# A change to a kernel

A Trainium2 kernel in Tile. Each change is traced through the code before it is run; then its result is given, and at the end why.

## The reference

~~~python
import jax, jax.numpy as jnp
from jax import lax
import numpy as np
D_MODEL = 1024
BATCH = 1
SEQ = 2048
DEPTH = 1
CHUNK = 64
HEAD_DIM = 64
N_HEADS_A = 8
N_HEADS_B = 8
D_A = N_HEADS_A * HEAD_DIM
D_B = N_HEADS_B * HEAD_DIM
D_MIX = D_A + D_B
N_LEFT_CHUNKS = 8
BAND_CHUNKS = N_LEFT_CHUNKS + 1
REL_CLIP = 128
Q_BLOCK = 128
D_FF = 2816
CONV_WIDTH = 3
LN_EPS = 1e-5
DEEPNORM_ALPHA = (2.0 * DEPTH) ** 0.25
DEEPNORM_BETA = (8.0 * DEPTH) ** -0.25
PROJ_COLS = 3 * D_A + N_HEADS_A + 3 * D_B
SPLITS = (D_A, 2 * D_A, 3 * D_A, 3 * D_A + N_HEADS_A,
          3 * D_A + N_HEADS_A + D_B, 3 * D_A + N_HEADS_A + 2 * D_B)
kernel_name = "hymba_style_fox_chunkband_convffn_deepnorm"
def layer_norm(x, g, b):
    xf = x.astype(jnp.float32)
    mu = jnp.mean(xf, axis=-1, keepdims=True)
    var = jnp.mean(jnp.square(xf - mu), axis=-1, keepdims=True)
    y = (xf - mu) * lax.rsqrt(var + LN_EPS)
    return (y * g.astype(jnp.float32) + b.astype(jnp.float32)).astype(x.dtype)
def split_heads(t, n_heads):
    b, s, _ = t.shape
    return t.reshape(b, s, n_heads, HEAD_DIM).transpose(0, 2, 1, 3)
def forgetting_attention(q, k, v, log_f):
    b, h, s, d = q.shape
    n_blk = s // Q_BLOCK
    cum = jnp.cumsum(log_f.astype(jnp.float32), axis=-1)
    q_blocks = q.reshape(b, h, n_blk, Q_BLOCK, d).transpose(2, 0, 1, 3, 4)
    c_blocks = cum.reshape(b, h, n_blk, Q_BLOCK).transpose(2, 0, 1, 3)
    starts = jnp.arange(n_blk, dtype=jnp.int32) * Q_BLOCK
    k_pos = jnp.arange(s, dtype=jnp.int32)
    scale = d ** -0.5
    def one_block(args):
        qb, cb, start = args
        logits = jnp.einsum('bhqd,bhkd->bhqk', qb, k).astype(jnp.float32) * scale
        logits = logits + cb[..., :, None] - cum[..., None, :]
        q_pos = start + jnp.arange(Q_BLOCK, dtype=jnp.int32)
        causal = k_pos[None, :] <= q_pos[:, None]
        logits = jnp.where(causal, logits, -jnp.inf)
        p = jax.nn.softmax(logits, axis=-1)
        return jnp.einsum('bhqk,bhkd->bhqd', p.astype(v.dtype), v)
    out = lax.map(one_block, (q_blocks, c_blocks, starts))
    return out.transpose(1, 2, 0, 3, 4).reshape(b, h, s, d)
def chunked_band_attention(q, k, v, rel_bias):
    b, h, s, d = q.shape
    n_c = s // CHUNK
    band = BAND_CHUNKS * CHUNK
    qc = q.reshape(b, h, n_c, CHUNK, d)
    pad = ((0, 0), (0, 0), (N_LEFT_CHUNKS, 0), (0, 0), (0, 0))
    kp = jnp.pad(k.reshape(b, h, n_c, CHUNK, d), pad)
    vp = jnp.pad(v.reshape(b, h, n_c, CHUNK, d), pad)
    band_idx = np.arange(n_c)[:, None] + np.arange(BAND_CHUNKS)[None, :]
    k_band = kp[:, :, band_idx].reshape(b, h, n_c, band, d)
    v_band = vp[:, :, band_idx].reshape(b, h, n_c, band, d)
    dist = (N_LEFT_CHUNKS * CHUNK + np.arange(CHUNK)[:, None]) - np.arange(band)[None, :]
    rel_idx = np.clip(dist, -REL_CLIP, REL_CLIP) + REL_CLIP
    bias = rel_bias.astype(jnp.float32)[:, rel_idx]
    valid = (np.arange(n_c)[:, None] + np.arange(band)[None, :] // CHUNK) >= N_LEFT_CHUNKS
    logits = jnp.einsum('bhcqd,bhckd->bhcqk', qc, k_band).astype(jnp.float32) * (d ** -0.5)
    logits = logits + bias[None, :, None, :, :]
    logits = jnp.where(valid[None, None, :, None, :], logits, -jnp.inf)
    p = jax.nn.softmax(logits, axis=-1)
    out = jnp.einsum('bhcqk,bhckd->bhcqd', p.astype(v.dtype), v_band)
    return out.reshape(b, h, s, d)
def token_mixer(x, w_in, b_forget, rel_bias, w_out):
    b, s, _ = x.shape
    proj = x @ w_in
    q_a, k_a, v_a, f_a, q_b, k_b, v_b = jnp.split(proj, SPLITS, axis=-1)
    log_f = jax.nn.log_sigmoid((f_a + b_forget).astype(jnp.float32)).transpose(0, 2, 1)
    y_a = forgetting_attention(split_heads(q_a, N_HEADS_A), split_heads(k_a, N_HEADS_A),
                               split_heads(v_a, N_HEADS_A), log_f)
    y_b = chunked_band_attention(split_heads(q_b, N_HEADS_B), split_heads(k_b, N_HEADS_B),
                                 split_heads(v_b, N_HEADS_B), rel_bias)
    y = jnp.concatenate([y_a, y_b], axis=1)
    y = y.transpose(0, 2, 1, 3).reshape(b, s, D_MIX)
    return y @ w_out
def conv_ffn(x, w_up, conv_w, conv_b, w_down):
    s = x.shape[1]
    u = x @ w_up
    u_pad = jnp.pad(u, ((0, 0), (CONV_WIDTH - 1, 0), (0, 0)))
    u = sum(u_pad[:, j:j + s, :] * conv_w[j] for j in range(CONV_WIDTH)) + conv_b
    value, gate = jnp.split(u, 2, axis=-1)
    return (value * jax.nn.gelu(gate)) @ w_down
def setup_inputs(seed: int = 0) -> dict:
    key = jax.random.key(seed)
    ks = jax.random.split(key, 16)
    f32 = jnp.float32
    x = jax.random.normal(ks[0], (BATCH, SEQ, D_MODEL), f32)
    col_scale = np.ones((PROJ_COLS,), np.float32)
    col_scale[2 * D_A:3 * D_A] = DEEPNORM_BETA
    col_scale[SPLITS[5]:] = DEEPNORM_BETA
    w_in = jax.random.normal(ks[1], (DEPTH, D_MODEL, PROJ_COLS), f32) * (D_MODEL ** -0.5) * jnp.asarray(col_scale)
    b_forget = jax.random.uniform(ks[2], (DEPTH, N_HEADS_A), f32, 2.0, 5.0)
    rel_bias = jax.random.normal(ks[3], (DEPTH, N_HEADS_B, 2 * REL_CLIP + 1), f32) * 0.5
    w_out = jax.random.normal(ks[4], (DEPTH, D_MIX, D_MODEL), f32) * (D_MIX ** -0.5) * DEEPNORM_BETA
    ln1_g = 1.0 + 0.05 * jax.random.normal(ks[5], (DEPTH, D_MODEL), f32)
    ln1_b = 0.02 * jax.random.normal(ks[6], (DEPTH, D_MODEL), f32)
    w_up = jax.random.normal(ks[7], (DEPTH, D_MODEL, 2 * D_FF), f32) * (D_MODEL ** -0.5)
    conv_w = jax.random.normal(ks[8], (DEPTH, CONV_WIDTH, 2 * D_FF), f32) * (CONV_WIDTH ** -0.5)
    conv_b = 0.02 * jax.random.normal(ks[9], (DEPTH, 2 * D_FF), f32)
    w_down = jax.random.normal(ks[10], (DEPTH, D_FF, D_MODEL), f32) * (D_FF ** -0.5) * DEEPNORM_BETA
    ln2_g = 1.0 + 0.05 * jax.random.normal(ks[11], (DEPTH, D_MODEL), f32)
    ln2_b = 0.02 * jax.random.normal(ks[12], (DEPTH, D_MODEL), f32)
    return {"x": x, "w_in": w_in, "b_forget": b_forget, "rel_bias": rel_bias, "w_out": w_out,
            "ln1_g": ln1_g, "ln1_b": ln1_b, "w_up": w_up, "conv_w": conv_w, "conv_b": conv_b,
            "w_down": w_down, "ln2_g": ln2_g, "ln2_b": ln2_b}
def reference(x, w_in, b_forget, rel_bias, w_out, ln1_g, ln1_b, w_up, conv_w, conv_b,
              w_down, ln2_g, ln2_b):
    for l in range(DEPTH):
        mix = token_mixer(x, w_in[l], b_forget[l], rel_bias[l], w_out[l])
        x = layer_norm(DEEPNORM_ALPHA * x + mix, ln1_g[l], ln1_b[l])
        ffn = conv_ffn(x, w_up[l], conv_w[l], conv_b[l], w_down[l])
        x = layer_norm(DEEPNORM_ALPHA * x + ffn, ln2_g[l], ln2_b[l])
    return x
_drawn_inputs = setup_inputs
def setup_inputs(seed=0):
    import zlib
    import numpy as np
    out = dict(_drawn_inputs(seed))
    spreads = {}
    factors = {'rel_bias': 7.119, 'conv_b': 6.395, 'ln2_b': 2.892}
    for name, (base, spread) in spreads.items():
        noise = np.random.default_rng([zlib.crc32(name.encode()), seed]).standard_normal(out[name].shape)
        drawn = base * np.exp(spread * noise) if base else spread * noise
        out[name] = __import__('jax').numpy.asarray(drawn.astype(out[name].dtype))
    for name, factor in factors.items():
        out[name] = (out[name] * factor).astype(out[name].dtype)
    return out
~~~

## The kernel

This version passes the check below. Parts that the changes do not touch are left out, as marked.

~~~python
import collections
import itertools
from contextlib import ExitStack
import concourse.bass as bass
import concourse.tile as tile
from concourse import mybir
from concourse._compat import with_exitstack
from concourse.masks import make_identity
F32 = mybir.dt.float32
F32R = mybir.dt.float32r
BF16 = mybir.dt.bfloat16
AF = mybir.ActivationFunctionType
ALU = mybir.AluOpType
AX = mybir.AxisListType
PSUM = bass.MemoryType.PSUM
DRAM = bass.MemoryType.DRAM
P = 128
S = 2048
D = 1024
KT = D // P
HD = 64
NP = 8
CH = 512
HS = S // 2
NCH = S // CH
TQ = CH // P
D_FF = 2816
NF = D_FF // P
BAND = 640
MROW = 96
ALPHA = 2.0 ** 0.25
EPS = 1e-5
SCALE = HD ** -0.5
# ... lines 34 to 48 stand in the diff
ADD, SUB = ALU.add, ALU.subtract
DOWN = {
    1: ((0, 0), (1, 1), ADD, (0, 0), (1, 1), ADD, ((1, 1, ADD), (0, 0, ADD))),
    2: ((1, 0), (1, 1), ADD, (0, 0), None, None, ((1, 0, ADD), (1, 1, SUB))),
    3: ((0, 0), None, None, (0, 1), (1, 1), SUB, ((0, 1, ADD), (1, 1, ADD))),
    4: ((1, 1), None, None, (1, 0), (0, 0), SUB, ((0, 0, ADD), (1, 0, ADD))),
# ... lines 55 to 71 left out
GELUS = 2
# ... lines 73 to 75 left out
def f32(ap):
    return ap.bitcast(F32)
# ... lines 78 to 96 left out
):
    nc = tc.nc
    def tl(pool, shape, dt, tag, bufs=None):
        return pool.tile(shape, dt, tag=tag, name=tag, bufs=bufs)
    consts = ctx.enter_context(tc.tile_pool(name="consts", bufs=1))
    dram = ctx.enter_context(tc.tile_pool(name="dram", bufs=1, space=DRAM))
# ... lines 103 to 127 left out
    for s in range(2):
# ... lines 129 to 133 left out
        ones_s.append(r)
# ... lines 135 to 137 left out
    nc.gpsimd.affine_select(
        out=sel_f, in_=sel_f, compare_op=ALU.is_ge, fill=0.0,
        base=1, pattern=[[2, 2], [0, HD]], channel_multiplier=-1,
    )
    nc.gpsimd.affine_select(
        out=sel_f, in_=sel_f, compare_op=ALU.is_ge, fill=0.0,
        base=0, pattern=[[-2, 2], [0, HD]], channel_multiplier=1,
    )
    nc.vector.tensor_copy(sel, sel_f)
    qh_d = tl(dram, [NP, P, S], F32, "qh_d")
    ql_d = tl(dram, [NP, P, S], F32, "ql_d")
    kh_d = tl(dram, [NP, P, S], F32, "kh_d")
    kl_d = tl(dram, [NP, P, S], F32, "kl_d")
    v_d = tl(dram, [2 * NP, P, S // P, P], F32, "v_d")
# ... lines 152 to 159 stand in the diff
    halo = tl(consts, [P, 2, NF, 2], F32, "halo")
    cw = tl(consts, [P, 2, NF, 4], F32, "cw")
    nc.sync.dma_start(cw, conv)
    def split(hi, lo, src, hi_eng, lo_eng):
        if hi_eng is nc.scalar:
            nc.scalar.activation(hi, src, AF.Copy)
        else:
            hi_eng.tensor_copy(hi, src)
        lo_eng.tensor_tensor(lo, src, f32(hi), op=ALU.subtract)
    def mm3(acc, wh, wl, mh, ml, first, last):
        nc.tensor.matmul(acc, wh, mh, start=first, stop=False)
        nc.tensor.matmul(acc, wh, ml, start=False, stop=False)
        nc.tensor.matmul(acc, wl, mh, start=False, stop=last)
    class Slots:
        def __init__(self):
            self.now, self.free, self.held = 0, [], {}
        def add(self, pool, n):
            self.free += [(0, (pool, f"slot{i}")) for i in range(n)]
        def get(self, dt=F32):
            self.now += 1
            pool, tag = slot = self.free.pop(0)[1]
            tile = tl(pool, [P, CH], dt, tag)
            self.held[id(tile)] = slot, tile
            return tile
        def put(self, *tiles, delay=0):
            self.free += [(self.now + delay, self.held.pop(id(t))[0]) for t in tiles]
            self.free.sort(key=lambda x: x[0])
    class Banks:
        def __init__(self):
            self.pools, self.n = [], 0
        def add(self, pool, n):
            self.pools += [pool] * n
            self.n = 0
        def get(self):
            self.n += 1
            return tl(self.pools[(self.n - 1) % len(self.pools)], [P, CH], F32, "acc")
    class Choice:
        def __init__(self):
            self.dve = self.pool = 0.0
# ... lines 199 to 215 left out
    def load_weights(src, mem):
        raws = [mem.get() for _ in range(2)]
        for n in range(2):
            half = f32(raws[n]).rearrange("p (k m) -> p k m", m=P)
            nc.sync.dma_start(half, src[:, KT // 2 * n : KT // 2 * (n + 1)])
        return raws
    def split_weights(raws, mem):
        ws = []
        for raw in raws:
            ws.append((mem.get(F32R), mem.get(F32R)))
            split(*ws[-1], f32(raw), nc.scalar, nc.gpsimd)
            mem.put(raw)
        return ws
    def weights(src, mem):
        return split_weights(load_weights(src, mem), mem)
    def part(ws, k):
        ks = slice(k % (KT // 2) * P, (k % (KT // 2) + 1) * P)
        return [w[:, ks] for w in ws[k // (KT // 2)]]
# ... lines 234 to 270 stand in the diff
            nc.vector.tensor_scalar(u, e, 1.0, None, op0=ALU.add)
            nc.scalar.activation(l, u, AF.Ln)
            nc.vector.scalar_tensor_tensor(e, u, -1.0, e, op0=ALU.add, op1=ALU.subtract)
            nc.vector.reciprocal(u, u)
            nc.vector.tensor_mul(e, e, u)
            nc.vector.tensor_sub(l, l, e)
            nc.vector.tensor_scalar(z, z, 0.0, None, op0=ALU.min)
            before = state.get("cum", 0.0)
            nc.vector.tensor_tensor_scan(u, l, z, before, op0=ALU.add, op1=ALU.subtract)
            end = tl(consts, [8, 1], F32, f"cum_end{c % 2}")
            nc.vector.tensor_copy(end, u[:, CH - 1 : CH])
            state["cum"] = end
            ch, cl = e.bitcast(F32R), l.bitcast(F32R)
# ... lines 284 to 354 stand in the diff
            KB.append(t)
        QB = []
        for n in range(2):
            t = tl(cst, [P, CH], F32R, f"qb{n}")
# ... lines 359 to 364 stand in the diff
            nonlocal loads
            h = 2 * p + s
            hs = slice(HD * s, HD * s + HD)
            ks = slice(cc * CH, (cc + 1) * CH)
            kb = KB[loads % len(KB)]
            loads += 1
            ka = tl(kv, [P, CH], F32R, "ka")
            vv = tl(kv, [P, TQ, P], F32R, "vv")
            nc.sync.dma_start(f32(kb[0:HD]), kh_d[p, hs, ks])
            if p < 4:
                nc.sync.dma_start(f32(kb[HD : HD + 2]), cum_d[h, :, ks])
            else:
                nc.gpsimd.memset(f32(kb[HD : HD + 2]), 0.0)
            nc.sync.dma_start(f32(ka[0:HD]), kh_d[p, hs, ks])
            nc.sync.dma_start(f32(ka[HD:P]), kl_d[p, hs, ks])
            nc.sync.dma_start(f32(vv), v_d[h, :, TQ * cc : TQ * cc + TQ, :])
            head["k", cc] = ka, kb, vv
        def load_bias(head, h):
            bq = tl(sm, [P, BAND], F32, "bq", 1)
            bt = tl(sm, [P, 2 * P], F32, "bt", 2)
            b0 = tl(sm, [P, 1], F32, "b0", 2)
# ... lines 386 to 388 left out
            nc.vector.tensor_scalar(bq, bq, b0, None, op0=ALU.subtract)
# ... lines 390 to 394 left out
        def maxima(p, s, c, head, qs):
# ... lines 396 to 398 left out
            cs = slice(c * CH, (c + 1) * CH)
# ... lines 400 to 409 left out
            for t in range(TQ):
# ... lines 411 to 418 left out
                for g, (cc, k0, k1) in enumerate(pieces):
# ... lines 420 to 422 left out
                    sc = tl(ps_s, [P, CH], F32, "sc")
# ... lines 424 to 444 left out
        def logits(p, s, c, head, qs, acc, n, j):
# ... lines 446 to 465 left out
            st = tl(ps_t, [P, CH], F32, "st")
# ... lines 467 to 483 left out
        def join(s, y, yt):
            hs = slice(HD * s, HD * s + HD)
            sw = tl(yp, [P, CH], F32, "sw", 1)
            nc.scalar.activation(sw[hs], y[HD - HD * s : P - HD * s], AF.Copy)
            nc.vector.tensor_tensor(yt[hs], y[hs], sw[hs], op=ALU.add)
        def finish(p, c, sums):
            ss = tl(ps_s, [P, CH], F32, "sc")
            for s in range(2):
                sh = tl(yp, [P, CH], F32R, "sum_h")
                sl = tl(yp, [P, CH], F32R, "sum_l")
                split(sh, sl, sums[s], nc.scalar, nc.vector)
                nc.tensor.matmul(ss[:2], ones_s[s], sh, start=s == 0, stop=False)
                nc.tensor.matmul(ss[:2], ones_s[s], sl, start=False, stop=s == 1)
            row = tl(yp, [2, CH], F32, "row", 1)
            nc.scalar.activation(row, ss[:2], AF.Copy)
            nc.sync.dma_start(sum_d[p, c], row)
            rc = tl(sm, [P, 2, TQ], F32, "rc", 2)
            nc.sync.dma_start(rc, sum_d[p, c].rearrange("s (p i) -> p s i", p=P))
            rh = tl(sm, [P, 2, TQ], F32R, "rh", 2)
            rl = tl(sm, [P, 2, TQ], F32R, "rl", 2)
            nc.vector.reciprocal(rc, rc)
            split(rh, rl, rc, nc.vector, nc.vector)
            nc.sync.dma_start(rec_d[p, c, :, 0].rearrange("s (p i) -> p s i", p=P), f32(rh))
            nc.sync.dma_start(rec_d[p, c, :, 1].rearrange("s (p i) -> p s i", p=P), f32(rl))
        def scale(p, c, yt):
            rr = tl(yp, [4, CH], F32R, "row", 1)
            nc.sync.dma_start(f32(rr), rec_d[p, c].rearrange("s l t -> (s l) t"))
# ... lines 511 to 522 stand in the diff
        sums = {}
        later = []
        now = 0
        def start(n):
            if n == len(work):
                return None, None, iter(())
            p, s, c = work[n]
            ready(p)
            if c == chunks[0]:
# ... lines 532 to 539 left out
        def run_later(until):
            while later and later[0][0] <= until:
                later.pop(0)[1]()
        def defer(lag, fn):
            later.append((now + lag, fn))
            later.sort(key=lambda x: x[0])
        def weigh(y, v, ph, pl, w, first, last):
            nc.tensor.matmul(y[:, w], v, ph, start=first, stop=False)
# ... lines 548 to 554 stand in the diff
                defer(LAG_S, lambda: finish(p, c, (sums[p, c], acc)))
                defer(LAG_R, lambda: scale(p, c, yts[p, c]))
        hd, qs, ahead = start(0)
        run_all(ahead)
        for i, (p, s, c) in enumerate(work):
            nhd, nqs, ahead = start(i + 1)
            if p < 4 or c == 0:
# ... lines 562 to 568 stand in the diff
                c1 = work[i + 1][2]
                pieces = TQ * (c1 + 1 if work[i + 1][0] < 4 else min(2, c1 + 1))
            done = 0
            for n, j in enumerate(order):
                run_later(now)
                tile_of = logits(p, s, c, hd, qs, acc, n, j)
                last = n == len(order) - 1
                defer(LAG_P, lambda y=y, t=tile_of, n=n, last=last: weigh(y, *t, n == 0, last))
                if last:
                    defer(LAG_P, lambda p=p, s=s, c=c, y=y, acc=acc: close(p, s, c, y, acc))
                while done * len(order) < pieces * (n + 1):
                    next(ahead, None)
                    done += 1
                now += 1
                yield UNIT
            run_all(ahead)
            hd, qs = nhd, nqs
        while later:
            now += 1
            run_later(now)
    class Step:
        def __init__(self, load, prepare, multiply, slots, time):
            self.load, self.prepare, self.multiply = load, prepare, multiply
            self.slots, self.time = slots, time
    def out_steps(c, mem, zp, banks, state, done):
        cs = slice(c * CH, (c + 1) * CH)
        ys, before = [], []
        def turn(m, z0):
            z, stt = state["z"], state["stt"]
            zt = f32(z0)
            tps = banks.get()
            for t in range(TQ):
                nc.tensor.transpose(tps[:, t * P : t * P + P], zt[:, t * P : t * P + P], ident)
            mem.put(z0)
            j, d = m // 4, m % 4 * P
            for t in range(TQ):
                nc.scalar.activation(f32(z[t][j])[:, d : d + P], tps[:, t * P : t * P + P], AF.Copy)
                if m % 4 == 3:
                    nc.vector.bn_stats(stt[:, t, j], f32(z[t][j]))
        def product_step(m):
            ws = []
# ... lines 610 to 622 stand in the diff
                    state["stt"] = tl(zp, [P, TQ, 2, 6], F32, "bn", 2)
                acc = banks.get()
                for k in range(KT):
                    mm3(acc, *part(ws, k), *ys[k], k == 0, k == KT - 1)
                    yield 0.65
                    if before and k == TURN:
                        turn(*before.pop())
                        yield 0.4
                mem.put(*sum(ws, ()))
                z0 = mem.get()
                zt = f32(z0)
                nc.sync.dma_start(zt, xT[:, m, cs])
                nc.vector.scalar_tensor_tensor(zt, zt, ALPHA, acc, op0=ALU.mult, op1=ALU.add)
                before.append((m, z0))
                if m == KT - 1:
                    mem.put(*sum(ys, ()))
                    turn(*before.pop())
                    yield 0.4
                    done()
            return Step(load, prepare, multiply, 3 if m else 19, 5.4)
        return [product_step(m) for m in range(KT)]
    def scale_add(z, scale, bias, eng):
        if eng is nc.vector:
            nc.vector.scalar_tensor_tensor(z, z, scale, bias, op0=ALU.mult, op1=ALU.add)
# ... lines 647 to 649 left out
    def out_norm(c, mem, zp, banks, sink, gains, state):
        z = state["z"]
        mv = tl(zp, [P, TQ, 2], F32, "mv", 2)
        sd = tl(zp, [P, TQ], F32, "sd", 2)
        for t in range(TQ):
            nc.vector.bn_aggr(mv[:, t], state["stt"][:, t])
        nc.scalar.activation(sd, mv[:, :, 1], AF.Sqrt, bias=eps_t)
        nc.vector.reciprocal(sd, sd)
        for t in range(TQ):
            for j in range(2):
                zj = f32(z[t][j])
                nc.vector.scalar_tensor_tensor(zj, zj, mv[:, t, 0:1], f32(gains[j]), op0=ALU.subtract, op1=ALU.mult)
                scale_add(zj, sd[:, t : t + 1], f32(gains[2 + j]), nc.gpsimd if j else nc.vector)
                r0 = c * CH + t * P
                nc.sync.dma_start(x1_d[r0 : r0 + P, CH * j : CH * j + CH], zj)
            yield YT
        for k in range(KT):
            tps = banks.get()
            for t in range(TQ):
                zk = f32(z[t][k // 4])[:, k % 4 * P : k % 4 * P + P]
                nc.tensor.transpose(tps[:, t * P : t * P + P], zk, ident)
            z0 = mem.get()
            zt = f32(z0)
            nc.scalar.activation(zt, tps, AF.Copy)
            sink(k, zt)
            mem.put(z0)
            if k % 4 == 3:
                mem.put(*(z[t][k // 4] for t in range(TQ)))
            yield YK
    def convolve(v, src, s, f, before):
        w0, w1, w2, cb = (cw[:, s, f, n : n + 1] for n in range(4))
        nc.scalar.activation(v, src, AF.Identity, bias=cb, scale=w2)
        nc.vector.scalar_tensor_tensor(v[:, 1:], src[:, : CH - 1], w1, v[:, 1:], op0=ALU.mult, op1=ALU.add)
        nc.vector.scalar_tensor_tensor(v[:, 2:], src[:, : CH - 2], w0, v[:, 2:], op0=ALU.mult, op1=ALU.add)
        if before is not None:
            nc.vector.scalar_tensor_tensor(v[:, 0:2], before, w0, v[:, 0:2], op0=ALU.mult, op1=ALU.add)
            nc.vector.scalar_tensor_tensor(v[:, 0:1], before[:, 1:2], w1, v[:, 0:1], op0=ALU.mult, op1=ALU.add)
    def gate(f, c, value, g, mem):
        nc.scalar.activation(f32(g), f32(g), AF.Gelu_apprx_tanh)
# ... lines 689 to 715 stand in the diff
            self.loaded = self.prepared = 0
        def ahead(self, i):
            steps = self.steps
            while self.loaded < min(len(steps), i + AHEAD_L + 1):
                need = steps[self.loaded].slots
# ... lines 721 to 724 left out
            while self.prepared < min(self.loaded, i + AHEAD_P + 1):
                steps[self.prepared].prepare()
                self.prepared += 1
        def run(self):
            for i, step in enumerate(self.steps):
                self.ahead(i)
                choice.tick(step.time)
                run_all(step.multiply() or ())
                if self.chores:
                    self.chores.popleft()()
            while self.chores:
                self.chores.popleft()()
    def nothing():
        pass
    def ffn_up2(ca, fs, mem, banks):
        HK = KT // 2
        xs = {}
        before, steps = [], []
        def subtract(o, x, y):
# ... lines 744 to 763 left out
        def half(src):
            return src.rearrange("p (k m) -> p k m", m=P)
        def outputs(f, r):
            choice.spend(7.7)
            c = [[f32(r[2 * i + j]) for j in range(2)] for i in range(2)]
            for q in range(2):
                vs = []
# ... lines 771 to 779 left out
        def block_steps(f):
# ... lines 781 to 798 left out
            def product_step(n):
# ... lines 800 to 806 left out
                def prepare():
                    src = operand[n]()
# ... lines 809 to 811 left out
                def multiply():
                    acc = banks.get()
                    for k in range(HK):
                        ks = slice(P * k, P * k + P)
# ... lines 816 to 832 left out
    def ffn_down2(ca, mem, zp, banks, gains, later, end):
        HF = NF // 2
        h, w, zs, accs = {}, {}, {}, {}
        done = set()
# ... lines 837 to 842 left out
        def combine(u, v, op, eng):
            src, tmp = f32(u), []
            if v is not None:
                tmp = [mem.get()]
                src = f32(tmp[0])
                choice.engine().tensor_tensor(src, f32(u), f32(v), op=op)
            hi, lo = mem.get(F32R), mem.get(F32R)
# ... lines 850 to 852 left out
        def add(n, t):
            for i, j, op in DOWN[n][6]:
                z = f32(zs[i, j, t])
                scale = 1.0 if (i, j, t) in done else ALPHA
                done.add((i, j, t))
                choice.spend(0.66)
                nc.vector.scalar_tensor_tensor(z, z, scale, accs[n, t], op0=ALU.mult, op1=op)
# ... lines 860 to 883 left out
        held = []
        def product_step(g, k, n):
# ... lines 886 to 888 left out
            def load():
                for i, j in ((i0, j0), u2) if u2 else ((i0, j0),):
                    if (i, j, k) not in h:
                        h[i, j, k] = mem.get()
                        cs = slice((ca + i) * CH, (ca + i + 1) * CH)
# ... lines 894 to 904 left out
            def multiply():
                if k == 0:
                    for t in range(TQ):
                        accs[n, t] = banks.get()
# ... lines 909 to 914 left out
                if hold:
                    held.append(ops)
                for t in range(TQ):
                    sl = slice(t * P, t * P + P)
                    if not hold:
                        mm3(accs[n, t], *(o[:, sl] for o in ops[:2]), *ops[2:], k == 0, k == HF - 1)
                    elif k == HF - 1:
                        for o in held:
                            mm3(accs[n, t], o[0][:, sl], o[1][:, sl], *o[2:], False, o is ops)
                    if k == HF - 1:
                        add(n, t)
                        if hold:
                            run_all(finish(0, [t]))
                if not hold:
                    mem.put(*ops)
                if k == HF - 1 and ns == (7,) and not end:
                    later(finish(0, range(TQ)), 2 * TQ + 1)
# ... lines 932 to 980 stand in the diff
        def load_norms():
            for n in range(4):
                nc.sync.dma_start(f32(gains[n]), ln2[n // 2, n % 2 * CH : n % 2 * CH + CH].partition_broadcast(P))
        def normed(c, state):
            def done():
                later(out_norm(c, mem, zp, banks, to_dram(c), gains, state), KT + TQ + 1)
# ... lines 987 to 993 stand in the diff
            state = {}
            outs.append(out_steps(c, mem, zp, banks, state, normed(c, state)))
        for n, i in enumerate(FPOS):
            outs[0].insert(i, first[n])
        down01 = ffn_down2(0, mem, zp, banks, gains, later, False)
        for n, i in zip(range(4), XPOS):
            down01.insert(len(down01) - i, second[n])
        down23 = ffn_down2(2, mem, zp, banks, gains, later, True)
        work = Pipeline(mem, outs[0] + up01 + outs[1] + down01 + up23 + down23, chores)
        work.run()
def _pack(inputs):
# ... lines 1005 to 1013 left out
    def kt(w):
        return w.reshape(KT, P, w.shape[1]).transpose(1, 0, 2)
    w_qk = np.stack([
# ... lines 1017 to 1019 left out
    w_v = np.stack([kt(w_in[:, cols[i][2] + 256 * j :][:, :256]) for i in range(2) for j in range(2)])
    w_f = kt(w_in[:, 1536:1544])
# ... lines 1022 to 1025 left out
    w_up = g["w_up"][0].reshape(KT, P, 2, NF, P).transpose(3, 1, 2, 0, 4)
# ... lines 1027 to 1045 left out
def kernel(**inputs):
# ... lines 1047 to 1050 left out
    for name, a in _pack(inputs).items():
        arrays[f"in_{name}_dram"] = a
        args.append(
            nc.dram_tensor(f"in_{name}_dram", a.shape, mybir.dt.from_np(a.dtype), kind="ExternalInput").ap()
        )
    args.append(nc.dram_tensor("out_dram", (S, D), F32, kind="ExternalOutput").ap())
# ... lines 1057 to 1060 left out
~~~

## The check

Each version is built for the chip and then run in the instruction-level simulator with its race detector on. The run must end, and the outputs must be finite and agree with the reference within bounds. A version can fail by a data race, a semaphore race, a deadlock, NaN or inf, wrong values, a read of memory that it has not written, or a refusal by the build. The simulator fills memory that was never written with NaN and refuses most reads of bytes that still belong to an earlier tile. Tile gives a tile its slot at its first write; tiles of one tag take their slots in the order in which the code first writes them, while other ready work may be reordered; a deadlock over slots is found when the kernel is built.

## Change 1, to the kernel above

~~~diff
--- before.py
+++ after.py
@@ -34,15 +34,15 @@
 NEG = -1e30
 LOWEST = -3e38
 PT = 3
-W1A, W1D = 220, 437
-W2A, W2D = 400, 440
+RATE1, RATE2 = 1.31, 0.78
+KV, NKB, NSUM = 5, 6, 4
+DLY_E = 8
 LAG_P = 3
 HP = 1
 LAG_S = 4
 LAG_R = 14
 UNIT = 1.0
-SLOTS_A, SLOTS_B = 44, 56
-F0 = 16
+SLOTS_A, SLOTS_B = 54, 46
 HELD = 8
 UP_ORDER = (1, 6, 7, 5, 2, 3, 4)
 UP_SUMS = {6: ((1, 0),), 7: ((2, 1),), 5: ((1, 1), (3, 2)), 2: ((0, 0),), 3: ((1, 1),), 4: ((2, 2),)}
@@ -152,8 +152,7 @@
     cum_d = tl(dram, [8, 2, S], F32, "cum_d")
     sum_d = tl(dram, [NP, NCH, 2, CH], F32, "sum_d")
     rec_d = tl(dram, [NP, NCH, 2, 2, CH], F32, "rec_d")
-    yh_d = tl(dram, [NP, P, S], F32, "yh_d")
-    yl_d = tl(dram, [NP, P, S], F32, "yl_d")
+    y_d = tl(dram, [NP, P, S], F32, "y_d")
     x1_d = tl(dram, [S, D], F32, "x1_d")
     h_d = tl(dram, [NF, P, S], F32, "h_d")
     x1t_d = tl(dram, [NCH, KT, P, CH], F32, "x1t_d")
@@ -234,37 +233,34 @@
     def run_all(work):
         for _ in work:
             pass
-    def weave(a, na, b, nb):
-        da = db = 0.0
-        while True:
-            first = da * nb <= db * na
-            step = next(a if first else b, None)
-            if step is None:
-                run_all(b if first else a)
-                return
-            if first:
-                da += step
-            else:
-                db += step
-    def projection(half, res, wp, ev, ps, state):
-        chunks = range(half * HS // CH, (half + 1) * HS // CH)
-        early = weights(w_qk[0, 0], wmem)
-        xh, xl = {}, {}
-        for c in chunks:
+    class Stream:
+        def __init__(self, work):
+            self.work, self.length = work, 0.0
+        def step(self):
+            t = next(self.work, None)
+            self.length += t or 0.0
+            return t is not None
+    def weave(a, dense, rate):
+        done, start = 0.0, dense.length
+        for unit in a:
+            done += unit
+            while dense.length - start < done * rate and dense.step():
+                pass
+    def projection(mem, banks, state):
+        xs = {}
+        def load_tokens(c):
             for k in range(KT):
-                raw = tl(wp, [P, CH], F32, "v_raw", 4)
+                raw = mem.get()
                 nc.sync.dma_start(raw, xT[:, k, c * CH : (c + 1) * CH])
-                xh[k, c] = tl(res, [P, CH], F32R, f"xh{k}_{c - chunks[0]}")
-                xl[k, c] = tl(res, [P, CH], F32R, f"xl{k}_{c - chunks[0]}")
-                split(xh[k, c], xl[k, c], raw, nc.scalar, nc.vector)
+                xs[k, c] = mem.get(F32R), mem.get(F32R)
+                split(*xs[k, c], raw, nc.scalar, nc.vector)
+                mem.put(raw)
         def gates(c, f):
-            acc = tl(ps, [P, CH], F32, "acc")
+            acc = banks.get()
             for t in range(TQ):
                 nc.tensor.transpose(acc[:8, t * P : t * P + P], f[:, t], ident)
-            z = tl(ev, [8, CH], F32, "qk_h")
-            u = tl(ev, [8, CH], F32, "qk_l")
-            e = tl(ev, [8, CH], F32, "qk_h")
-            l = tl(ev, [8, CH], F32, "qk_l")
+            tiles = [mem.get() for _ in range(4)]
+            z, u, e, l = (t[:8] for t in tiles)
             nc.vector.tensor_scalar(z, acc[:8], bf_t, None, op0=ALU.add)
             nc.vector.scalar_tensor_tensor(u, z, -1.0, z, op0=ALU.mult, op1=ALU.min)
             nc.scalar.activation(e, u, AF.Exp)
@@ -284,71 +280,90 @@
             split(ch, cl, u, nc.vector, nc.vector)
             nc.sync.dma_start(cum_d[:, 0, c * CH : (c + 1) * CH], e)
             nc.sync.dma_start(cum_d[:, 1, c * CH : (c + 1) * CH], l)
-        for g in range(4):
-            nv = 264 if g == 0 else 256
-            vh = tl(wp, [P, KT, 264], F32R, "vh", 1)
-            vl = tl(wp, [P, KT, 264], F32R, "vl", 1)
-            for k in range(0, KT, 2):
-                raw = tl(wp, [P, 2, 264], F32, "v_raw", 4)
-                nc.sync.dma_start(raw[:, :, :256], w_v[g, :, k : k + 2])
+            mem.put(*tiles, delay=16)
+        def value_weights(g):
+            ws = []
+            for k in range(0, KT, 1 if g == 0 else 2):
+                raw, hi, lo = mem.get(), mem.get(F32R), mem.get(F32R)
                 if g == 0:
-                    nc.sync.dma_start(raw[:, :, 256:], w_f[:, k : k + 2])
-                ks = slice(k, k + 2)
-                split(vh[:, ks, :nv], vl[:, ks, :nv], raw[:, :, :nv], nc.scalar, nc.gpsimd)
-            for p in (2 * g, 2 * g + 1):
-                for j, (hd, ld) in enumerate(((qh_d, ql_d), (kh_d, kl_d))):
-                    ws = weights(w_qk[p, j], wmem) if p + j else early
-                    for c in chunks:
-                        acc = tl(ps, [P, CH], F32, "acc")
+                    n = 264
+                    nc.sync.dma_start(raw[:, :256], w_v[g, :, k])
+                    nc.sync.dma_start(raw[:, 256:n], w_f[:, k])
+                    ws.append((hi[:, :n], lo[:, :n]))
+                else:
+                    n = CH
+                    nc.sync.dma_start(raw.rearrange("p (k d) -> p k d", k=2), w_v[g, :, k : k + 2])
+                    ws += [(hi[:, :256], lo[:, :256]), (hi[:, 256:], lo[:, 256:])]
+                split(hi[:, :n], lo[:, :n], raw[:, :n], nc.scalar, nc.gpsimd)
+                mem.put(raw)
+                held.extend((hi, lo))
+            return ws
+        early = weights(w_qk[0, 0], mem)
+        for half in range(2):
+            chunks = range(half * HS // CH, (half + 1) * HS // CH)
+            if half == 0:
+                for c in chunks:
+                    load_tokens(c)
+            for g in range(4):
+                for p in (2 * g, 2 * g + 1):
+                    for j, (hd, ld) in enumerate(((qh_d, ql_d), (kh_d, kl_d))):
+                        ws = weights(w_qk[p, j], mem) if p + j + half else early
+                        for c in chunks:
+                            acc = banks.get()
+                            for k in range(KT):
+                                mm3(acc, *part(ws, k), *xs[k, c], k == 0, k == KT - 1)
+                                yield 0.65
+                            hi, lo = mem.get(F32R), mem.get(F32R)
+                            sc = SCALE if j == 0 else 1.0
+                            nc.scalar.activation(hi, acc, AF.Copy, scale=sc)
+                            nc.vector.scalar_tensor_tensor(
+                                lo, acc, sc, f32(hi), op0=ALU.mult, op1=ALU.subtract
+                            )
+                            nc.sync.dma_start(hd[p, :, c * CH : (c + 1) * CH], f32(hi))
+                            nc.sync.dma_start(ld[p, :, c * CH : (c + 1) * CH], f32(lo))
+                            mem.put(hi, lo, delay=DLY_E)
+                        mem.put(*sum(ws, ()))
+                    if p % 2 == 0:
+                        held = []
+                        vs = value_weights(g)
+                nv = 264 if g == 0 else 256
+                for c in chunks:
+                    if g == 0:
+                        f = tl(small, [P, TQ, 8], F32, "f", 2)
+                    for t in range(TQ):
+                        o = slice(t * P, t * P + P)
+                        acc = banks.get()
                         for k in range(KT):
-                            mm3(acc, *part(ws, k), xh[k, c], xl[k, c], k == 0, k == KT - 1)
-                            yield 0.65
-                        if c == chunks[-1]:
-                            wmem.put(*sum(ws, ()))
-                        hi = tl(ev, [P, CH], F32R, "qk_h")
-                        lo = tl(ev, [P, CH], F32R, "qk_l")
-                        sc = SCALE if j == 0 else 1.0
-                        nc.scalar.activation(hi, acc, AF.Copy, scale=sc)
-                        nc.vector.scalar_tensor_tensor(
-                            lo, acc, sc, f32(hi), op0=ALU.mult, op1=ALU.subtract
+                            mm3(acc[:, :nv], *(x[:, o] for x in xs[k, c]), *vs[k], k == 0, k == KT - 1)
+                            yield 0.33
+                        if g == 0:
+                            nc.vector.tensor_copy(f[:, t], acc[:, 256:264])
+                        tile = mem.get(F32R)
+                        vt = tile.rearrange("p (h d) -> p h d", d=P)
+                        src = acc[:, :256].rearrange("p (h d) -> p h d", d=HD)
+                        nc.scalar.activation(vt[:, :, :HD], src, AF.Copy)
+                        nc.vector.tensor_tensor(vt[:, :, HD:], src, f32(vt[:, :, :HD]), op=ALU.subtract)
+                        nc.sync.dma_start(
+                            v_d[4 * g : 4 * g + 4, :, TQ * c + t, :].rearrange("h p d -> p h d"), f32(vt)
                         )
-                        nc.sync.dma_start(hd[p, :, c * CH : (c + 1) * CH], f32(hi))
-                        nc.sync.dma_start(ld[p, :, c * CH : (c + 1) * CH], f32(lo))
-            for c in chunks:
-                if g == 0:
-                    f = tl(ev, [P, TQ, 8], F32, "f")
-                for t in range(TQ):
-                    o = slice(t * P, t * P + P)
-                    acc = tl(ps, [P, CH], F32, "acc")
-                    for k in range(KT):
-                        mm3(acc[:, :nv], xh[k, c][:, o], xl[k, c][:, o], vh[:, k, :nv], vl[:, k, :nv],
-                            k == 0, k == KT - 1)
-                        yield 0.33
+                        mem.put(tile, delay=DLY_E)
                     if g == 0:
-                        nc.vector.tensor_copy(f[:, t], acc[:, 256:264])
-                    vt = tl(ev, [P, 4, P], F32R, "vt")
-                    src = acc[:, :256].rearrange("p (h d) -> p h d", d=HD)
-                    nc.scalar.activation(vt[:, :, :HD], src, AF.Copy)
-                    nc.vector.tensor_tensor(vt[:, :, HD:], src, f32(vt[:, :, :HD]), op=ALU.subtract)
-                    nc.sync.dma_start(
-                        v_d[4 * g : 4 * g + 4, :, TQ * c + t, :].rearrange("h p d -> p h d"), f32(vt)
-                    )
-                if g == 0:
-                    gates(c, f)
-            state["groups"] += 1
-    def attention(ctx2, chunks, ready=lambda p: None):
-        len_k = chunks[-1] + 1
-        yp = ctx2.enter_context(tc.tile_pool(name="a_y", bufs=1))
-        pp = ctx2.enter_context(tc.tile_pool(name="a_p", bufs=3))
-        sm = ctx2.enter_context(tc.tile_pool(name="a_sm", bufs=4))
-        qp = ctx2.enter_context(tc.tile_pool(name="a_q", bufs=2))
-        kv = ctx2.enter_context(tc.tile_pool(name="a_kv", bufs=2 * len_k - (len_k > 2) * 2))
-        cst = ctx2.enter_context(tc.tile_pool(name="a_cst", bufs=1))
-        ps_s = ctx2.enter_context(tc.tile_pool(name="a_ps", bufs=2, space=PSUM))
-        ps_t = ctx2.enter_context(tc.tile_pool(name="a_pt", bufs=2, space=PSUM))
-        ps_y = ctx2.enter_context(tc.tile_pool(name="a_py", bufs=1, space=PSUM))
+                        gates(c, f)
+                    if g == 3:
+                        mem.put(*(x for k in range(KT) for x in xs[k, c]))
+                        if half == 0:
+                            load_tokens(c + 2)
+                mem.put(*held)
+                state["groups"] += 1
+    def attention_pools(st):
+        side = "right"
+        def pool(name, bufs, space=bass.MemoryType.SB):
+            return st.enter_context(tc.tile_pool(name=name, bufs=bufs, space=space, side=side))
+        yp, pp, sm, qp = pool("a_y", 1), pool("a_p", 3), pool("a_sm", 4), pool("a_q", 2)
+        kv, cst = pool("a_kv", KV), pool("a_cst", 1)
+        ps = pool("a_ps", 2, PSUM), pool("a_pt", 2, PSUM), pool("a_py", 1, PSUM)
         KB = []
-        for n in range(2 * len_k - 1):
+        for n in range(NKB):
             t = tl(cst, [P, CH], F32R, f"kb{n}")
             nc.gpsimd.memset(f32(t[HD:P]), 0.0)
             nc.gpsimd.memset(f32(t[MROW : MROW + 1]), 1.0)
@@ -359,6 +374,9 @@
             nc.vector.memset(f32(t[HD:P]), 0.0)
             nc.vector.memset(f32(t[HD : HD + 2]), 1.0)
             QB.append(t)
+        return yp, pp, sm, qp, kv, *ps, KB, QB
+    def attention(pools, chunks, ready):
+        yp, pp, sm, qp, kv, ps_s, ps_t, ps_y, KB, QB = pools
         loads = 0
         steps = 0
         def load_keys(head, p, s, cc):
@@ -511,12 +529,7 @@
             rb = tl(ps_s, [P, CH], F32, "sc")
             nc.tensor.matmul(rb, sel, rr, start=True, stop=True)
             nc.vector.tensor_tensor(yt, rb, yt, op=ALU.mult)
-            yh = tl(yp, [P, CH], F32R, "yh")
-            yl = tl(yp, [P, CH], F32R, "yl")
-            split(yh, yl, yt, nc.scalar, nc.vector)
-            cs = slice(c * CH, (c + 1) * CH)
-            nc.sync.dma_start(yh_d[p, :, cs], f32(yh))
-            nc.sync.dma_start(yl_d[p, :, cs], f32(yl))
+            nc.sync.dma_start(y_d[p, :, c * CH : (c + 1) * CH], yt)
         work = [(p, s, c) for p in range(NP) for s in range(2) for c in chunks]
         head = {}
         yts = {}
@@ -548,7 +561,7 @@
             nc.tensor.matmul(y[:, w], v, pl, start=False, stop=last)
         def close(p, s, c, y, acc):
             if s == 0:
-                yts[p, c] = tl(yp, [P, CH], F32, "yt", len(chunks) + 1)
+                yts[p, c] = tl(yp, [P, CH], F32, "yt", 3)
                 sums[p, c] = acc
             join(s, y, yts[p, c])
             if s == 1:
@@ -562,7 +575,7 @@
                 order = list(range(TQ * c + TQ))
             else:
                 order = [TQ * c - 1] + list(range(TQ * c - 4, TQ * c - 1)) + list(range(TQ * c, TQ * c + TQ))
-            acc = tl(yp, [P, CH], F32, "sums", len(chunks) + 2)
+            acc = tl(yp, [P, CH], F32, "sums", NSUM)
             y = tl(ps_y, [P, CH], F32, "y")
             pieces = 0
             if i + 1 < len(work):
@@ -610,13 +623,16 @@
             def load():
                 if m == 0:
                     for k in range(KT):
-                        hi, lo = mem.get(F32R), mem.get(F32R)
-                        nc.sync.dma_start(f32(hi), yh_d[k, :, cs])
-                        nc.sync.dma_start(f32(lo), yl_d[k, :, cs])
-                        ys.append((hi, lo))
+                        ys.append(mem.get())
+                        nc.sync.dma_start(ys[k], y_d[k, :, cs])
                 ws.extend(load_weights(w_out[m], mem))
             def prepare():
                 ws[:] = split_weights(ws, mem)
+                if m == 0:
+                    for k, raw in enumerate(ys):
+                        ys[k] = mem.get(F32R), mem.get(F32R)
+                        split(*ys[k], raw, nc.scalar, nc.vector)
+                        mem.put(raw)
             def multiply():
                 if m == 0:
                     state["z"] = [[mem.get() for _ in range(2)] for _ in range(TQ)]
@@ -689,27 +705,6 @@
         nc.vector.tensor_mul(f32(value), f32(value), f32(g))
         nc.sync.dma_start(h_d[f, :, c * CH : (c + 1) * CH], f32(value))
         mem.put(value, g, delay=DLY_V)
-    def ffn_up(c, xs, fs, mem, banks):
-        convolved = []
-        for f in fs:
-            vs = [mem.get() for _ in range(2)]
-            for s in range(2):
-                ws = weights(w_up[f, :, s], mem)
-                acc = banks.get()
-                for k in range(KT):
-                    mm3(acc, *part(ws, k), *xs[k], k == 0, k == KT - 1)
-                    yield 0.65
-                mem.put(*sum(ws, ()))
-                hb = halo[:, s, f]
-                convolve(f32(vs[s]), acc, s, f, hb if c else None)
-                if c < NCH - 1:
-                    nc.vector.tensor_copy(hb, acc[:, CH - 2 :])
-            convolved.append((f, c, *vs, mem))
-            if len(convolved) == GELUS or f == fs[-1]:
-                for v in convolved:
-                    gate(*v)
-                convolved.clear()
-        mem.put(*sum(xs, ()))
     class Pipeline:
         def __init__(self, mem, steps, chores):
             self.mem, self.steps, self.chores = mem, steps, chores
@@ -932,49 +927,44 @@
             return Step(load, prepare, multiply, 4, 2.6)
         return [product_step(g, k, n) for g, o in enumerate(DOWN_ORDER) for k in range(HF) for n in o[0]]
     with ExitStack() as st:
-        res = st.enter_context(tc.tile_pool(name="p_res", bufs=1))
-        wp = st.enter_context(tc.tile_pool(name="p_w", bufs=2))
-        ev = st.enter_context(tc.tile_pool(name="p_ev", bufs=2))
-        ps = st.enter_context(tc.tile_pool(name="p_ps", bufs=3, space=PSUM))
-        wmem = Slots()
-        wmem.add(st.enter_context(tc.tile_pool(name="p_ws", bufs=1)), 10)
-        bf_t = tl(res, [8, 1], F32, "bf_t")
+        small = st.enter_context(tc.tile_pool(name="small", bufs=1))
+        zp = small
+        mem, banks = Slots(), Banks()
+        mem.add(st.enter_context(tc.tile_pool(name="d_s", bufs=1)), SLOTS_A)
+        banks.add(st.enter_context(tc.tile_pool(name="d_ps", bufs=3, space=PSUM)), 3)
+        bf_t = tl(small, [8, 1], F32, "bf_t")
         nc.sync.dma_start(bf_t, b_f)
-        state = {"groups": 0}
-        work = itertools.chain(*(projection(half, res, wp, ev, ps, state) for half in range(2)))
-        def project(p):
-            while state["groups"] <= p // 2:
-                next(work)
-        project(0)
-        weave(attention(st, [0, 1], project), W1A, work, W1D)
-    with ExitStack() as st:
-        zp = st.enter_context(tc.tile_pool(name="g_z", bufs=1))
-        mem, banks = Slots(), Banks()
-        mem.add(st.enter_context(tc.tile_pool(name="g_s", bufs=1)), SLOTS_A)
-        banks.add(st.enter_context(tc.tile_pool(name="g_ps", bufs=3, space=PSUM)), 3)
-        gains = [mem.get() for _ in range(4)]
-        for n in range(4):
-            src = ln1[n // 2, n % 2 * CH : n % 2 * CH + CH]
-            nc.sync.dma_start(f32(gains[n]), src.partition_broadcast(P))
+        gains = []
         def to_dram(c):
             return lambda k, zt: nc.sync.dma_start(x1t_d[c, k], zt)
-        def dense():
+        state = {"groups": 0}
+        def dense_work():
+            yield from projection(mem, banks, state)
+            for n in range(4):
+                gains.append(mem.get())
+                src = ln1[n // 2, n % 2 * CH : n % 2 * CH + CH]
+                nc.sync.dma_start(gains[n], src.partition_broadcast(P))
             for c in range(2):
-                xs, state = [], {}
-                def sink(k, zt):
-                    to_dram(c)(k, zt)
-                    xs.append((mem.get(F32R), mem.get(F32R)))
-                    split(*xs[k], zt, nc.vector, nc.vector)
-                for step in out_steps(c, mem, zp, banks, state, nothing):
+                part = {}
+                for step in out_steps(c, mem, zp, banks, part, nothing):
                     step.load()
                     step.prepare()
                     yield from step.multiply()
-                yield from out_norm(c, mem, zp, banks, sink, gains, state)
-                yield from ffn_up(c, xs, range(F0), mem, banks)
+                yield from out_norm(c, mem, zp, banks, to_dram(c), gains, part)
+        dense = Stream(dense_work())
+        def projected(groups):
+            while state["groups"] < groups:
+                dense.step()
         with ExitStack() as inner:
-            weave(attention(inner, [2, 3]), W2A, dense(), W2D)
-        mem.add(st.enter_context(tc.tile_pool(name="f_s", bufs=1)), SLOTS_B)
-        banks.add(st.enter_context(tc.tile_pool(name="f_ps", bufs=5, space=PSUM)), 5)
+            pools = attention_pools(inner)
+            projected(1)
+            weave(attention(pools, [0, 1], lambda p: projected(p // 2 + 1)), dense, RATE1)
+            weave(attention(pools, [2, 3], lambda p: projected(4 + p // 2 + 1)), dense, RATE2)
+        while dense.step():
+            pass
+        side = dict(side="right")
+        mem.add(st.enter_context(tc.tile_pool(name="r_s", bufs=1, **side)), SLOTS_B)
+        banks.add(st.enter_context(tc.tile_pool(name="r_ps", bufs=5, space=PSUM, **side)), 5)
         chores = collections.deque()
         def later(work, n):
             chores.extend([lambda: next(work, None)] * n)
@@ -987,7 +977,7 @@
                 if c == NCH - 1:
                     chores.append(load_norms)
             return done
-        first, up01 = ffn_up2(0, range(F0, NF), mem, banks)
+        first, up01 = ffn_up2(0, range(NF), mem, banks)
         second, up23 = ffn_up2(2, range(NF), mem, banks)
         outs = []
         for c in range(2, NCH):
~~~

### Trace

1. Hunks in order.
- Constants: `KV, NKB, NSUM = 5, 6, 4`, `DLY_E`, weave rates, `SLOTS_A, SLOTS_B = 54, 46`.
- DRAM: `yh_d`/`yl_d` become `y_d`.
- `Stream` is added, `weave` takes a rate, and `projection` now uses `mem` (slots) and `banks`, with new value-weight tiles, gates and token loads.
- `attention_pools` is opened once on the right side. `kv` has 5 bufs and there are 6 `KB` tiles; both were sized by `len_k`.
- `scale` stores `yt` raw; `yt` has 3 bufs and `sums` 4.
- `out_steps` loads `y_d` and splits it in `prepare`.
- `ffn_up` is removed. The driver has one dense stream, and `ffn_up2` takes all of `range(NF)`.

2. Do 54 slots cover the projection? The tokens of two chunks take 8*2*2 = 32. `value_weights(0)` adds 16, giving 48. `weights` for p=1 loads 2 raws (50), then `split` goes 52, 51, 53, 52. The eviction `hi, lo = mem.get(F32R), mem.get(F32R)` gives 54, and `mem.put(hi, lo, delay=DLY_E)` returns them. `free.pop(0)` ignores the delay except for order, so the list never runs empty. The `gates` tiles are taken after `mem.put(*sum(ws, ()))`: 48+4. At g=3 only 8 tiles are held, and `load_tokens(c + 2)` follows the put of that chunk's 16. The count closes at exactly 54.

3. New operands. `raw[:, 256:n]` is 8 columns, matching `w_f[:, k]`. `acc[:, :264]` is 1056 bytes, inside one 2 KiB bank. The slices `t[:8]` for `z, u, e, l` are fp32 SBUF, and `e.bitcast(F32R)` keeps the size. GpSimd touches only SBUF in the weight split, as the Trainium skill's PSUM page requires. `split(*ys[k], raw, ...)` writes F32R tiles before `mm3` reads them. The local `part = {}` lives in `dense_work`, while `out_steps` calls the outer `part`. Legal.

4. PSUM: dense 3, `a_ps` 2, `a_pt` 2, `a_py` 1 = 8 banks. After `inner` closes, `r_ps` takes 5: 3+5 = 8. At the end the slots total 100, as 44+56 did. The attention-phase SBUF total cannot be formed, since the tags in `pp`, `qp` and part of `sm` are left out.

5. Is `y_d` read by the dense stream before attention [0, 1] is emitted? One half of projection is 16*2*8*0.65 = 166.4 plus 4*2*4*8*0.33 = 84.5, about 251; both are about 502. Phase one has 16 heads * 12 units = 192, times 1.31 = 251.5. The first group before the weave adds about 63. The stream stands near 314 of 502, so `out_steps` cannot start before phase two. `while later:` inside `attention` flushes all `scale` calls first. Closed.

6. Are keys read before projection writes them? `ready(p)` in `start` runs `projected(p // 2 + 1)`, or `projected(4 + p // 2 + 1)` for chunks 2 and 3, before that head's work. `state["groups"] += 1` comes after the group's stores. Closed.

7. `yt` with 3 bufs equals the former `len(chunks) + 1`, and `sums` 4 equals `len(chunks) + 2`. No change for either call. The removed `ffn_up` blocks 0..15 are covered by `ffn_up2(0, range(NF), ...)`, and `x1t_d` is still written by `to_dram(c)`.

8. The key ring. `kb = KB[loads % len(KB)]; loads += 1`. These tiles are made once in `cst`, so a new load is a rewrite of the same tile and no fresh slot protects an older head. A later read in code order gets the new bytes. For chunks [0, 1], the current head at c=1 holds 2 and the next head's c=0 adds 1: 3 of 6. Closed for phase one.

9. Phase two, heads p<4, chunks [2, 3]. A head needs cc 0, 1, 2 for c=2 and cc 3 for c=3: 4 loads. Head 0 takes indices 0, 1, 2, 3. While head 0 runs c=3, `start(i + 1)` and `ahead` prepare head 1 at c=2, with loads 4, 5, 6. Formerly `2 * len_k - 1` = 7 gave load 6 its own tile. Now 6 % 6 = 0, which is `KB[0]`, head 0's keys for cc=0. Is head 0 finished with them?

10. Head 0 at c=3 has `order = list(range(TQ * c + TQ))`, j = 0..15, and cc=0 serves j = 0..3. The next head has `pieces = TQ * (c1 + 1)` = 12, i.e. 3 per t over 4 t's. With `while done * len(order) < pieces * (n + 1)`:
- n=0: 0<12, so done=1.
- n=1: 16<24, so done=2.
- n=2: 32<36, so done=3.
- n=3: 48<48 is false.

The third advance comes after `logits` for j=2 and before j=3. Three pieces for t=0 span cc 0, 1 and 2.

11. The line that calls `load_keys` is left out. If it stands in `start` or ahead of the loop over t, load 6 precedes j = 1..3 or all four. If it is lazy, at the piece itself, it precedes j=3. Only a load delayed one further advance (to n=4) would miss head 0's reads. `logits` is mostly left out too, but `kb` carries the `cum_d` rows at HD and the 1.0 row at `MROW`, which the logit product needs to apply decay and the maximum.

12. Would Tile hold the DMA back? It tracks accesses in code order, so the DMA into `KB[0]` waits for head 0's earlier reads. The `logits` at j=3 then waits for the DMA and reads head 1's keys. All accesses are ordered, so there is no race. The bytes are finite, so there is no NaN from unwritten memory. The logits pair head 0's query with another head's keys and another cumulative gate, against a maximum computed for the right keys.

13. Does `kv` at 5 bufs fail earlier? `ka` and `vv` are fresh tiles, so a next-head load waits until the current cc=0 or cc=1 tile is released. The former 6 was already below the 7 live, so waiting was tolerated. Whether `maxima` reads `ka` ahead of that release is left out, so a cycle is possible but not shown. For p>=4, `min(2, c1 + 1)` gives cc 1, 2 then 3: 3 loads per head, at most 5 live. The ring of 6 holds there.

14. Ranking. The ring wrap at load 6 affects heads with p<4 in phase two, on every schedule, provided `load_keys` is emitted no later than the first piece that uses its keys and not one advance late. The slot wait with `KV` = 5 is a weaker possibility, and the unformed SBUF total weaker still. The other hunks close. The forecast is finite wrong values in the forgetting attention of chunks 2 and 3. The chief doubt is the unseen place of the `load_keys` call.

Verdict before the run: it gives wrong values (chance of passing: 37 in 100).

### Result

The version produced NaN or inf.

~~~text
NonfiniteError: dt.float32@st_9018_set:[[512, 128], [1, 512]]_acted has 5351 nonfinite elements, 8.16497802734375%
~~~

## Trying a fix

Step 9 names the fault. The message's 5351 nonfinite values of 128 × 512 (8.165%) arise at an activation that reads `st`, likely an exponential overflowing under a maximum for other keys, contrary to step 12's finite outcome. Each load needs a fresh `kb` slot; a seventh ring tile would cost space.

~~~diff
--- before.py
+++ after.py
@@ -363,10 +363,4 @@
         kv, cst = pool("a_kv", KV), pool("a_cst", 1)
         ps = pool("a_ps", 2, PSUM), pool("a_pt", 2, PSUM), pool("a_py", 1, PSUM)
-        KB = []
-        for n in range(NKB):
-            t = tl(cst, [P, CH], F32R, f"kb{n}")
-            nc.gpsimd.memset(f32(t[HD:P]), 0.0)
-            nc.gpsimd.memset(f32(t[MROW : MROW + 1]), 1.0)
-            KB.append(t)
         QB = []
         for n in range(2):
@@ -375,16 +369,15 @@
             nc.vector.memset(f32(t[HD : HD + 2]), 1.0)
             QB.append(t)
-        return yp, pp, sm, qp, kv, *ps, KB, QB
+        return yp, pp, sm, qp, kv, *ps, QB
     def attention(pools, chunks, ready):
-        yp, pp, sm, qp, kv, ps_s, ps_t, ps_y, KB, QB = pools
-        loads = 0
+        yp, pp, sm, qp, kv, ps_s, ps_t, ps_y, QB = pools
         steps = 0
         def load_keys(head, p, s, cc):
-            nonlocal loads
             h = 2 * p + s
             hs = slice(HD * s, HD * s + HD)
             ks = slice(cc * CH, (cc + 1) * CH)
-            kb = KB[loads % len(KB)]
-            loads += 1
+            kb = tl(kv, [P, CH], F32R, "kb", NKB)
+            nc.gpsimd.memset(f32(kb[HD:P]), 0.0)
+            nc.gpsimd.memset(f32(kb[MROW : MROW + 1]), 1.0)
             ka = tl(kv, [P, CH], F32R, "ka")
             vv = tl(kv, [P, TQ, P], F32R, "vv")
~~~

A fresh `kb` tile cannot take head 0's slot until head 0's last read of it, and the memsets restore its fixed rows. Six slots of 2 KiB keep the space total. The new risk is a slot cycle at build, but `ka` with 5 slots already makes load 6 wait for load 1, likely later than `kb` waits for load 0. A left-out use of `KB`, or another fault behind this one, is the remaining doubt. Chance of passing: 77 in 100.

The patched version passed the check.

The pass confirms that the reuse of the key ring was the fault, and the patch cures it, though the patched version was not run on a chip. The call of `load_keys` stands in left-out lines, so it is the pass, and not the printed code, that shows load 6 coming before head 0's last read. That the exponential overflows rests on left-out lines too, as the try's "likely" says. The patch gives up key tiles initialised once: GpSimd now clears each load's tile. The `else` branch's `memset` of `kb[HD : HD + 2]` for p≥4 has become redundant and could go.

## Why change 1 failed

The deciding rule comes from the code: a tile created once and rewritten has no slot rotation, so a later read in code order gets the later bytes. Before the change, `2 * len_k - 1` gave the `[2, 3]` call 7 tiles, four loads of one head plus three of the next. A ring that is long enough therefore also keeps the keys, and the try's "Each load needs a fresh `kb` slot" is too strict. A chip would be harmed too, since the wrong operand is in the program itself; not run.

The trace in hindsight. Steps 9 to 11 reached the cause, but step 12 chose the wrong symptom. "The bytes are finite, so there is no NaN from unwritten memory" settled only the inputs. It went on to name "a maximum computed for the right keys" and never asked what exp does with a logit above its maximum.

The printed code points to the answer. The 1.0 row at `MROW` suggests that the maximum enters the product through the query side, and `cum_d` holds a running sum of negated log gates, with `b_forget` different per head. A mismatch of more than about 88 gives inf in fp32, and over 1024 or more positions the sums of two heads can differ by that much. Step 14 repeated "finite wrong values".

The second risk, in steps 13 and 14, was a wait on `KV` = 5, and the third was the SBUF total. The patched version keeps `KV` at 5 and the same number of key tiles, and it passed, so neither was a fault.

To carry over. When a change resizes a hand-rotated ring of persistent tiles, count the loads that the code issues after a given load and before the last read of that load's tile; the ring needs at least one tile more than that count. If the overwritten operand feeds an exponential whose maximum came from other keys, test for overflow before forecasting finite errors.
